# A change to a kernel

A Trainium2 kernel in raw Bass. Each change is traced through the code before it is run; then its result is given, and at the end why.

## The inputs

From the reference program:

~~~python
D_MODEL = 1024
BATCH = 1
SEQ = 1024
DEPTH = 1
DEC_BATCH = 8
DEC_SEQ = 8
PAST_LEN = 1024
PAGE_SIZE = 128
M_HEADS = 4
M_DQK = 128
M_DV = D_MODEL // M_HEADS
M_CHUNK = 64
A_HEADS = 16
A_KV = 4
A_HD = D_MODEL // A_HEADS
A_GROUP = A_HEADS // A_KV
WINDOW = 128
WIN_CACHE = min(WINDOW, PAST_LEN)
D_FF = 4 * D_MODEL
EPS = 1e-6
F_BIAS = 3.0
_SIZES = (M_HEADS * M_DQK, M_HEADS * M_DQK, M_HEADS * M_DV, M_HEADS * M_DV, M_HEADS, M_HEADS,
          A_HEADS * A_HD, A_KV * A_HD, A_KV * A_HD, D_MODEL, D_MODEL)
D_IN = 2 * M_HEADS * M_DQK + 2 * M_HEADS * M_DV + 2 * M_HEADS + A_HEADS * A_HD + 2 * A_KV * A_HD + 2 * D_MODEL
kernel_name = 'hybrid_mlstm_swa_sink_decoder_step'
_drawn_inputs = setup_inputs
def setup_inputs(seed: int = 0) -> dict:
    key = jax.random.key(seed)
    ks = jax.random.split(key, 20)
    nrm = lambda k, shape, scale: jax.random.normal(k, shape, jnp.float32) * scale
    b_i = nrm(ks[9], (DEPTH, M_HEADS), 0.1)
    b_f = F_BIAS + nrm(ks[10], (DEPTH, M_HEADS), 0.5)
    return {
        'x_prompt': nrm(ks[0], (BATCH, SEQ, D_MODEL), 1.0),
        'x_sample': nrm(ks[1], (DEC_BATCH, DEC_SEQ, D_MODEL), 1.0),
        'state_C': nrm(ks[2], (DEPTH, DEC_BATCH, M_HEADS, M_DQK, M_DV), 0.3),
        'state_n': nrm(ks[3], (DEPTH, DEC_BATCH, M_HEADS, M_DQK), 1.0),
        'state_m': jax.random.uniform(ks[4], (DEPTH, DEC_BATCH, M_HEADS), jnp.float32, -1.0, 1.0),
        'cache_k': nrm(ks[5], (DEPTH, DEC_BATCH, WIN_CACHE, A_KV, A_HD), 1.0),
        'cache_v': nrm(ks[6], (DEPTH, DEC_BATCH, WIN_CACHE, A_KV, A_HD), 1.0),
        'norm_attn': 1.0 + nrm(ks[7], (DEPTH, D_MODEL), 0.02),
        'w_in': nrm(ks[8], (DEPTH, D_MODEL, D_IN), D_MODEL ** -0.5),
        'b_gate': jnp.concatenate([b_i, b_f], axis=-1),
        'mlstm_norm': 1.0 + nrm(ks[11], (DEPTH, M_HEADS * M_DV), 0.02),
        'sinks': nrm(ks[12], (DEPTH, A_HEADS), 0.5),
        'w_out': nrm(ks[13], (DEPTH, D_MODEL, D_MODEL), D_MODEL ** -0.5),
        'norm_mlp': 1.0 + nrm(ks[14], (DEPTH, D_MODEL), 0.02),
        'w_up': nrm(ks[15], (DEPTH, D_MODEL, D_FF), D_MODEL ** -0.5),
        'w_down': nrm(ks[16], (DEPTH, D_FF, D_MODEL), D_FF ** -0.5),
        'norm_final': 1.0 + nrm(ks[17], (D_MODEL,), 0.02),
    }
def setup_inputs(seed=0):
    import zlib
    import numpy as np
    out = dict(_drawn_inputs(seed))
    spreads = {}
    factors = {'mlstm_norm': 21.572, 'sinks': 200.0, 'norm_mlp': 9.047, 'norm_final': 23.528}
    for name, (base, spread) in spreads.items():
        noise = np.random.default_rng([zlib.crc32(name.encode()), seed]).standard_normal(out[name].shape)
        drawn = base * np.exp(spread * noise) if base else spread * noise
        out[name] = __import__('jax').numpy.asarray(drawn.astype(out[name].dtype))
    for name, factor in factors.items():
        out[name] = (out[name] * factor).astype(out[name].dtype)
    return out
~~~

## The kernel

This version passes the check below. Parts that the changes do not touch are left out, as marked.

~~~python
from contextlib import ExitStack
import concourse.bass as bass
from concourse import mybir
F32 = mybir.dt.float32
F32R = mybir.dt.float32r
I32 = mybir.dt.int32
ALU = mybir.AluOpType
ACT = mybir.ActivationFunctionType
P = 128
D = 1024
SEQ = 1024
NSEQ = 8
DSEQ = 8
T = SEQ + NSEQ * DSEQ
NT = (T + P - 1) // P
KT = D // P
MH = 4
DK = 128
DV = 256
VA = DV + 1
HD = 64
NKV = 4
GRP = 4
# ... lines 24 to 28 left out
C_MK = C_MQ + MH * DK
C_MV = C_MK + MH * DK
# ... lines 31 to 37 left out
WCOLS = 256
BLK = KT * (WCOLS + 8)
# ... lines 40 to 42 left out
NG = FF // WCOLS
def rows_of(i):
    return P if i < NT - 1 else T - P * (NT - 1)
# ... lines 46 to 53 left out
BLOCKS = block_list()
# ... lines 55 to 57 left out
    return NT if BLOCKS[b][0] in NATURAL else 2 * len(CHUNKS)
FIRST_UNIT = [sum(n_units(x) for x in range(b)) for b in range(NPROJ + 1)]
PROJ_UNITS = FIRST_UNIT[NPROJ]
OUT_UNITS = 4 * NT
# ... lines 62 to 72 stand in the diff
HT = SEQ // 2
HB = HT // P
HD2 = D // 2
LAST = NG - 1
A11, A12, A22, A21, S1, S2, S3, S4 = 0, 1, 2, 3, 3, 4, 5, 6
B11, B12, B21, B22, T1, T2, T3, T4 = range(8)
PLACE = ["P1 0", "P5 0", "P5 1", "P1 1", "P5 2", "P5 3", "P1 2", "N 0", "N 1", "P1 3", "P7 0", "P7 1", "P7 2", "P2 0",
         "P7 3", "P6 0", "P6 1", "P2 1", "P6 2", "P6 3", "P4 0", "P2 2", "P4 1", "P4 2", "P4 3", "P2 3",
         "P3 0", "P3 1", "P3 2", "P3 3"]
BY_POOL = [x for x in PLACE if x[:2] in ("P1", "P2")]
BY_DVE = [x for x in PLACE if x[:2] not in ("P1", "P2")]
DN_UNITS, DN_READS, DN_COPIES = len(PLACE), len(BY_DVE), len(BY_POOL)
# ... lines 85 to 89 left out
def hid_parts(g, u):
# ... lines 91 to 96 left out
    else:
        if c0 < HT:
            out.append((A11 * HT + c0, c0, min(cn, HT - c0)))
        if isinstance(g, int) and g == LAST and c0 + cn > HT:
            lo = max(c0, HT)
# ... lines 102 to 108 left out
    n, out, at = sum(slots), [], 0
# ... lines 110 to 112 left out
        at = upto
# ... lines 114 to 122 left out
    out, at = [], 1
# ... lines 124 to 154 left out
GATES = {}
# ... lines 156 to 159 left out
def layer_kernel(nc, x_prompt, x_sample, state_C, state_n, state_m, cache_k, cache_v, norm_attn, w_in, b_gate,
# ... lines 161 to 166 left out
    def y_rows(i):
        return y_prompt[0, i * P:(i + 1) * P, :] if i < NT - 1 else ys_flat
    w_in_k = w_in[0].rearrange("(k p) c -> p k c", p=P)
# ... lines 170 to 175 left out
    with ctx:
        def scope_alloc(stack):
            def alloc(name, shape, dt=F32):
                return stack.enter_context(nc.sbuf_tensor(name, shape, dt))
            return alloc
        sb = scope_alloc(ctx)
        def sem(name):
            return ctx.enter_context(nc.semaphore(name))
        bank = [ctx.enter_context(nc.psum_tensor(f"bank{n}", [P, 512], F32)) for n in range(8)]
        ident = sb("ident", [P, P])
        with ExitStack() as s:
            kout = scope_alloc(s)("kout", [P, 2, NKV * HD])
        gain_b = sb("gain_b", [P, D])
        with ExitStack() as s:
            raw = scope_alloc(s)("raw", [P, 2, BLK])
        w_lo = sb("w_lo", [P, 2, BLK], F32R)
        w_hi = sb("w_hi", [P, 2, BLK], F32R)
        xT_hi = sb("xT_hi", [P, KT, T], F32R)
        xT_lo = sb("xT_lo", [P, KT, T], F32R)
        stat = sb("stat", [P, 3, NT])
        rstd = sb("rstd", [P, 3, NT])
        neghalf = sb("neghalf", [P, 2])
        mnorm = sb("mnorm", [P, KT])
        sink_b = sb("sink_b", [P, 16])
        sink_s = sb("sink_s", [P, 1])
        with ExitStack() as s:
            a = scope_alloc(s)
            x2 = a("x2", [P, NT, D])
            with ExitStack() as s2:
                a2 = scope_alloc(s2)
                ybuf = a2("ybuf", [P, 2, D])
                junk2 = a2("junk2", [P, D])
            e5 = a("e5", [P, 4, HD2])
            e6 = a("e6", [P, 4, HD2])
            e1 = a("e1", [P, 4, HD2])
            hf = a("hf", [P, 2, T])
            a_hi = a("a_hi", [P, 7 * HT], F32R)
            with ExitStack() as s2:
                sf = scope_alloc(s2)("sf", [P, 7, HT])
            a_lo = a("a_lo", [P, 7 * HT], F32R)
            smp = a("smp", [P, 2, 2 * NS], F32R)
            t_hi = a("t_hi", [P, 4 * HD2], F32R)
            with ExitStack() as s2:
                tf = scope_alloc(s2)("tf", [P, 4 * HD2])
            t_lo = a("t_lo", [P, 4 * HD2], F32R)
            relu = a("relu", [P, 2, 384])
        sig = sb("sig", [P, 2, 384])
        with ExitStack() as s:
            a = scope_alloc(s)
            xin = a("xin", [P, 3, D])
            xn = a("xn", [P, 2, D])
            junk = a("junk", [P, D])
        s = ExitStack()
        with s:
            a = scope_alloc(s)
            hT = a("hT", [P, KT, T])
# ... lines 232 to 246 left out
            with ExitStack() as s2:
                a2 = scope_alloc(s2)
# ... lines 249 to 266 left out
        with ExitStack() as s:
            a = scope_alloc(s)
            a("under_hT", [P, KT, T])
            avn = a("avn", [P, NT, NKV * HD])
            akT = a("akT", [P, 2, T])
            aqT = a("aqT", [P, KT, T])
# ... lines 273 to 278 stand in the diff
                pT = a2("pT", [P, 2, 2, GRP * P])
                ast = a2("ast", [P, 2, 6, GRP])
            with ExitStack() as s2:
                a2 = scope_alloc(s2)
                kc = a2("kc", [P, 2, NKV * HD])
                vc = a2("vc", [P, 2, NKV * HD])
                kcT = a2("kcT", [P, 2, 2, P])
                sprob = a2("sprob", [P, 2, 192])
                spT = a2("spT", [P, 2, P])
                o2 = a2("o2", [P, P])
                qsmp = a2("qsmp", [P, 2, NSEQ, GRP, DSEQ])
# ... lines 290 to 295 stand in the diff
        gain_in = sem("gain_in")
        const_in = sem("const_in")
        consts = sem("consts")
        norm_sq = sem("norm_sq")
        norm_rs = sem("norm_rs")
        norm_xn = sem("norm_xn")
        norm_tp = sem("norm_tp")
# ... lines 303 to 307 left out
        free_v = sem("free_v")
        act_chain = sem("act_chain")
        dve_chain = sem("dve_chain")
        pool_chain = sem("pool_chain")
# ... lines 312 to 371 left out
        ss_v = sem("ss_v")
# ... lines 373 to 377 left out
        sg_use = sem("sg_use")
        mg_hi = sem("mg_hi")
        mg_lo = sem("mg_lo")
# ... lines 381 to 384 left out
        lo_done = sem("lo_done")
# ... lines 386 to 389 left out
        s_f = sem("s_f")
# ... lines 391 to 393 left out
        c_added = sem("c_added")
        joined = sem("joined")
        y_out = [sem(f"y_out{n}") for n in range(2)]
        folded = sem("folded")
        folded_in = sem("folded_in")
        y_rdy = sem("y_rdy")
# ... lines 400 to 405 left out
        def part_cols(b, half):
            n = BLK if b == 0 else KT * WCOLS
            return slice(0, n) if half is None else slice(half * (n // 2), (half + 1) * (n // 2))
        def mq(p, hh, at):
            return hT[:, p * GRP + hh, at]
        def mk(p, hh, at):
            return hT[:, p * GRP + 2 + hh, at]
# ... lines 413 to 419 stand in the diff
            return v.rearrange("t (g c) -> t g c", g=GRP)
        def cols(i):
            return slice(i * P, i * P + rows_of(i))
# ... lines 423 to 429 left out
        def out_ring(m):
            return 8 if m < 3 * NT else 4
# ... lines 432 to 441 left out
        def read(g, n):
            return g * DN_READS + (OUT_UNITS + n)
        def score_bank(u, half):
# ... lines 445 to 463 stand in the diff
            def load_block(b):
                kind = BLOCKS[b][0]
                if b >= 2:
                    sp.wait_ge(*done_before(b - 2))
                r = raw[:, b % 2, 0:KT * WCOLS].rearrange("p (k c) -> p k c", k=KT)
# ... lines 469 to 476 stand in the diff
                    sp.dma_start(r, w_in_k[:, :, c0:c0 + WCOLS]).then_inc(raw_in[b % 2], 16)
                elif kind == "out":
                    cq = BLOCKS[b][1]
                    src = w_out[0].rearrange("(p h g c) n -> h p c g n", p=2, h=2, g=GRP)
                    for h in range(2):
                        for p in range(2):
                            sp.dma_start(r[64 * h:64 * h + 64, GRP * p:GRP * p + GRP, :],
                                         src[h, p, :, :, cq * WCOLS:(cq + 1) * WCOLS]).then_inc(raw_in[b % 2], 16)
                else:
                    c0 = {"aq": C_AQ, "mo": C_MO, "ga": C_GA, "gb": C_GB}[kind]
                    _, p, gg = BLOCKS[b]
                    for h in range(2):
                        for g in range(2):
                            at = c0 + (2 * p + h) * 256 + (2 * gg + g) * HD
                            sp.dma_start(r[:, :, (2 * g + h) * HD:(2 * g + h + 1) * HD],
                                         w_in_k[:, :, at:at + HD]).then_inc(raw_in[b % 2], 16)
            def small(dst, src):
                sp.dma_start(dst, src, allow_slow_non_contiguous=True).then_inc(const_in, 16)
            def load_x(i):
                if i >= 3:
                    sp.wait_ge(norm_xn, i - 2)
# ... lines 498 to 504 stand in the diff
            small(bias_f[:, :], b_gate[0, MH:2 * MH].unsqueeze(1))
# ... lines 506 to 519 left out
            def store_gate_rows():
# ... lines 521 to 524 left out
                sp.dma_start(p_m[0].rearrange("b h -> h b"), m_out[:, NSEQ:NSEQ + 1],
                             allow_slow_non_contiguous=True).then_inc(out_dma, 16)
                sp.dma_start(s_m[0].rearrange("b h -> h b"), m_out[:, 0:NSEQ],
                             allow_slow_non_contiguous=True).then_inc(out_dma, 16)
# ... lines 529 to 588 left out
            def fill(units):
                for b, u in units:
                    if u == 0:
                        load_block(b + 1)
# ... lines 593 to 655 left out
            def dn_dma(g):
                sp.dma_start(raw[:, 1, 0:2 * D].rearrange("p (k c) -> p k c", k=2),
                             w_dn_k[:, bass.ds(2 * g, 2), :]).then_inc(raw_in[1], 16)
# ... lines 659 to 662 left out
            with sp.Fori(1, NG) as g:
                sp.wait_ge(gemm_a, g * UP_UNITS + PROJ_UNITS)
                up_dma(g)
                sp.wait_ge(gemm_v, g * DN_UNITS + OUT_UNITS)
# ... lines 667 to 680 stand in the diff
            def tr(out, in_, rows):
                return nc.tensor.transpose(out, in_, ident[0:rows, 0:rows])
            def norm_transposes(t, src):
                i = t % NT
                rows = rows_of(i)
                pe.wait_ge(norm_xn, t + 1)
                for h in range(2):
                    n = 2 * t + h
                    if n >= 4:
                        pe.wait_ge(norm_lo, n - 3)
                    for k in range(4):
                        last = tr(bank[4 + n % 4][:, k * P:k * P + rows],
                                  src[0:rows, i % 2, (4 * h + k) * P:(4 * h + k + 1) * P], rows)
                    last.then_inc(norm_tp, 1)
# ... lines 695 to 706 stand in the diff
                        rhs = w_view(w, b, k)
                        out = bank[BANK_OF[n]][0:rows_of(u), 0:WCOLS + 8 if b == 0 else WCOLS]
# ... lines 709 to 817 left out
            def mlstm(p):
# ... lines 819 to 844 left out
                        fill(slots[x][-1])
# ... lines 846 to 860 stand in the diff
                if u >= 1:
                    pe.wait_ge(at_pc, u)
                for x in range(GRP):
                    last = tr(bank[6][:, x * P:(x + 1) * P], prob[:, u % 2, x, :], P)
                last.then_inc(at_t, 1)
            def at_values(pair):
# ... lines 867 to 872 left out
                for kb in range(2):
# ... lines 874 to 877 left out
                    if kb or i:
                        for half in range(2):
                            kv = 2 * p + half
# ... lines 881 to 911 left out
            def ss_values(b):
                pe.wait_ge(ss_te, b + 1)
# ... lines 914 to 922 stand in the diff
                    pe.wait_ge(ss_o, b)
                tr(bank[7][:, 0:P], o2[:, :], P).then_inc(ss_ot, 1)
            def prompt(p, fills):
                pe.wait_ge(free_a, ATT_FIRST + (ATT_UNITS[0] + ATT_UNITS[1] if p else 0))
                if p:
                    pe.wait_ge(ss_te, NSEQ)
# ... lines 929 to 944 stand in the diff
                for x, i in enumerate((NT - 2, NT - 1)):
# ... lines 946 to 954 left out
                for b in range(NSEQ):
# ... lines 956 to 961 left out
                    if b + 1 < NSEQ:
# ... lines 963 to 969 stand in the diff
                pe.wait_ge(consts, 4)
# ... lines 971 to 973 left out
            def fill(units):
# ... lines 975 to 982 stand in the diff
                if u + 2 < NT:
                    norm_transposes(u + 2, xn)
# ... lines 985 to 993 left out
            for cq in range(4):
                b = NPROJ + cq
                pe.wait_ge(w_lo_done, b + 1)
                for i in range(NT):
                    m = NT * cq + i
                    if cq == 0:
                        pe.wait_ge(mg_lo, i + 1)
                    if m >= out_ring(m):
                        pe.wait_ge(free_v, m - out_ring(m) + 1)
# ... lines 1003 to 1009 stand in the diff
                    if cq == 3 and i >= 2:
                        norm_transposes(NT + i - 2, ybuf)
            def up_unit(g, u):
                tile, c = up_unit_of(g, u)
                c0, cn = CHUNKS[c]
                if not isinstance(g, int) or g:
                    name = PLACE[u - BANKS]
                    if name in BY_DVE:
                        pe.wait_ge(free_v, read(g, BY_DVE.index(name) + 1 - DN_READS))
                    else:
                        pe.wait_ge(free_c, g * DN_COPIES + (BY_POOL.index(name) + 1 - DN_COPIES))
                step = 0
# ... lines 1022 to 1139 left out
        def _(act):
            chain = [0]
            def link(ins):
                chain[0] += 1
                ins.then_inc(act_chain, 1)
                act.wait_ge(act_chain, chain[0])
            def split(b, half=None):
                act.wait_ge(raw_in[b % 2], RAW_AT[b])
                at = part_cols(b, half)
                nc.scalar.activation(w_hi[:, b % 2, at], raw[:, b % 2, at], ACT.Copy)\
                    .then_inc(w_hi_half if half == 0 else w_hi_done, 1)
# ... lines 1151 to 1157 left out
            def round_x(t):
                i = t % NT
                for h in range(2):
                    n = 2 * t + h
                    act.wait_ge(norm_tp, n + 1)
                    if t >= NT and h == 0:
                        act.wait_ge(gemm_v, 3 * NT + i + 1)
                    nc.scalar.activation(xT_hi[:, 4 * h:4 * h + 4, cols(i)], half_view(4 + n % 4, rows_of(i)),
                                         ACT.Copy).then_inc(norm_hi, 1)
# ... lines 1167 to 1273 left out
            def fill(units):
                for b, u in units:
                    read_unit(b, u)
                    if u in (SPLIT_AT, SPLIT_AT + 1):
                        split(b + 1, u - SPLIT_AT)
# ... lines 1279 to 1310 left out
            def at_copy(u):
                act.wait_ge(at_t, u + 1)
                if u >= 2:
                    act.wait_ge(at_v, u // 2)
                nc.scalar.activation(pT[:, u % 2, 0, :], bank[6][:, :], ACT.Copy).then_inc(at_pc, 1)
# ... lines 1316 to 1336 left out
            def ss_out(b):
                act.wait_ge(ss_ot, b + 1)
                for half in range(2):
                    at = slice(64 * half, 64 * half + 64)
                    src = bank[7][at, 0:P].rearrange("c (p h r) -> c p h r", p=2, h=2)[:, :, half, :]
                    dst = aqT[at, :, SEQ + b * DSEQ:SEQ + (b + 1) * DSEQ]
                    for p in range(2):
                        ins = nc.scalar.activation(dst[:, p * GRP:(p + 1) * GRP, :],
                                                   src[:, p, :].rearrange("c (g t) -> c g t", g=GRP), ACT.Copy)
# ... lines 1346 to 1363 stand in the diff
                act.wait_ge(ko_t, 2)
                nc.scalar.activation(kout[:, 0, :], bank[5][:, 0:256], ACT.Copy).then_inc(ko_e, 1)
                nc.scalar.activation(kout[0:64, 1, :], bank[6][0:64, 0:256], ACT.Copy).then_inc(ko_e, 1)
# ... lines 1367 to 1369 left out
                for b in range(NSEQ):
# ... lines 1371 to 1373 left out
                    if b >= 1:
                        ss_out(b - 1)
                    ss_pT(b)
# ... lines 1377 to 1390 stand in the diff
                if u + 3 < NT:
                    square_x(u + 3)
# ... lines 1393 to 1404 left out
            prompt_act(0, FILL_P0)
            sampled_act(FILL_SS)
# ... lines 1407 to 1416 stand in the diff
            split(NPROJ + 1)
            split(NPROJ + 2)
            split(NPROJ + 3)
            def split_mlp(raw_n, slot):
                act.wait_ge(raw_in[slot], raw_n)
                n = KT * WCOLS
                nc.scalar.activation(w_hi[:, slot, 0:n], raw[:, slot, 0:n], ACT.Copy).then_inc(w_hi_done, 1)
# ... lines 1424 to 1443 left out
            def read_up(g):
                sums = not isinstance(g, int) or g < LAST
# ... lines 1446 to 1497 left out
        def _(dve):
            chain = [0]
            def link(ins):
                chain[0] += 1
                ins.then_inc(dve_chain, 1)
                dve.wait_ge(dve_chain, chain[0])
            def split(b, half=None):
                if half == 0:
                    dve.wait_ge(w_hi_half, b - 1)
                else:
                    dve.wait_ge(w_hi_done, b + 1)
                at = part_cols(b, half)
                ins = nc.vector.tensor_tensor(w_lo[:, b % 2, at], raw[:, b % 2, at], w_hi[:, b % 2, at].bitcast(F32),
                                              ALU.subtract)
                if half != 0:
                    ins.then_inc(w_lo_done, 1)
            def normalise(t, src, dst, wait_slot):
                i = t % NT
                rows = rows_of(tile_of(t))
                dve.wait_ge(norm_rs, t + 1)
                wait_slot()
                return nc.vector.scalar_tensor_tensor(dst[0:rows, i % 2, :], src, rstd[0:rows, t // NT, i:i + 1],
                                                      gain_b[0:rows, :], ALU.mult, ALU.mult)
            def norm_tile(t, src, dst):
                def slot():
                    if t % NT >= 2:
                        dve.wait_ge(norm_tp, 2 * (t - 1))
                normalise(t, src, dst, slot).then_inc(norm_xn, 1)
            def rest_x(t):
                i = t % NT
                for h in range(2):
                    n = 2 * t + h
                    dve.wait_ge(norm_hi, n + 1)
                    out = xT_lo[:, 4 * h:4 * h + 4, cols(i)]
                    nc.vector.tensor_tensor(out, half_view(4 + n % 4, rows_of(i)),
                                            xT_hi[:, 4 * h:4 * h + 4, cols(i)].bitcast(F32),
                                            ALU.subtract).then_inc(norm_lo, 1)
# ... lines 1535 to 1639 left out
            def fill(units):
                for b, u in units:
                    if (b, u) in GATES:
                        gated(b, u)
                    if u in (SPLIT_AT, SPLIT_AT + 1):
                        split(b + 1, u - SPLIT_AT)
# ... lines 1646 to 1719 left out
            def ss_divide(b):
# ... lines 1721 to 1725 left out
                nc.vector.tensor_scalar(v, v, st[:, 5:6], None, ALU.mult).then_inc(ss_p, 1)
            def ss_gather(b):
                dve.wait_ge(ss_v, b + 1)
                if b >= 1:
                    dve.wait_ge(ss_ot, b)
                if b == 0:
                    link(nc.vector.memset(o2[:, :], 0.0))
# ... lines 1733 to 1739 stand in the diff
                at_mask(u0)
# ... lines 1741 to 1743 left out
                for n in range(HALF):
# ... lines 1745 to 1749 left out
                    else:
                        if n + 1 < HALF:
# ... lines 1752 to 1758 stand in the diff
                    ins = nc.vector.tensor_copy(qsmp[:, p, :, :, :].rearrange("c b g t -> c g b t"),
# ... lines 1760 to 1765 stand in the diff
                    fill(fills[2 * b + 1])
# ... lines 1767 to 1771 left out
            def gated(b, u):
                kind, p, gg = BLOCKS[b]
# ... lines 1774 to 1782 left out
                elif kind == "ga":
                    dve.wait_ge(sg_use, m - 5)
                    nc.vector.scalar_tensor_tensor(h, g, 1.0, h, ALU.add, ALU.mult).then_inc(sg_use, 1)
                else:
                    a = aqT[:, j, c0:c0 + cn]
                    dve.wait_ge(sg_use, 48)
                    dve.wait_ge(at_o, NB * (p + 1))
                    dve.wait_ge(ss_o, NSEQ)
                    link(nc.vector.scalar_tensor_tensor(a, g, 1.0, a, ALU.add, ALU.mult))
# ... lines 1792 to 1800 stand in the diff
                if i < NT:
                    norm_tile(i, xin[0:rows_of(i), i % 3, :], xn)
# ... lines 1803 to 1815 left out
            sampled_dve(FILL_SS)
# ... lines 1817 to 1825 stand in the diff
            def split_mlp(count, slot):
                dve.wait_ge(w_hi_done, count)
                n = KT * WCOLS
                nc.vector.tensor_tensor(w_lo[:, slot, 0:n], raw[:, slot, 0:n], w_hi[:, slot, 0:n].bitcast(F32),
                                        ALU.subtract).then_inc(w_lo_done if slot else up_lo, 1)
# ... lines 1831 to 1856 left out
            def rest_sum(n):
                at = slice(n * HT, (n + 1) * HT)
                nc.vector.tensor_tensor(a_lo[:, at], sf[:, n, :], a_hi[:, at].bitcast(F32), ALU.subtract).then_inc(s_l, 1)
            def hidden(g):
                sums = not isinstance(g, int) or g < LAST
                for u in range(UP_UNITS):
# ... lines 1863 to 1877 left out
                    ins.then_inc(lo_done, 1)
                    if u == 2:
                        if sums:
# ... lines 1881 to 1891 stand in the diff
                        nc.vector.tensor_tensor(t_lo[:, :], tf[:, :], t_hi[:, :].bitcast(F32),
                                                ALU.subtract).then_inc(t_l, 1)
                    if u == 4:
                        dve.wait_ge(s_h, g * 4 + 1)
                        dve.wait_ge(s_f, g * 4 + 2)
# ... lines 1897 to 1905 stand in the diff
                if first:
                    nc.vector.tensor_copy(v, src).then_inc(free_v, 1)
                else:
                    nc.vector.tensor_tensor(v, src, v, ALU.add).then_inc(free_v, 1)
            def half_of(i, half):
                return x2[:, i, half * HD2:(half + 1) * HD2]
            def collect(g):
                first = isinstance(g, int) and g == 0
                for q in range(4):
# ... lines 1915 to 1924 stand in the diff
                    add(g, f"P4 {q}", half_of(HB + q, 0))
                for q in range(4):
                    add(g, f"P3 {q}", half_of(q, 1))
            def accumulate(n):
                i = DN_ORDER[n]
                for half in range(2):
# ... lines 1931 to 1936 stand in the diff
                    dve.wait_ge(folded, half + 1)
                    v = x2[0:NS, NT - 1, half * 512:half * 512 + 512]
# ... lines 1939 to 1941 left out
            with dve.Fori(1, LAST) as g:
# ... lines 1943 to 1956 stand in the diff
            for n in range(2, NT):
# ... lines 1958 to 1964 left out
        def _(pool):
            chain = [0]
            def link(ins):
                chain[0] += 1
                ins.then_inc(pool_chain, 1)
                pool.wait_ge(pool_chain, chain[0])
# ... lines 1971 to 1976 left out
            def rms(t):
                rows = rows_of(tile_of(t))
# ... lines 1979 to 2101 left out
            def split_up(g):
                pool.wait_ge(w_hi_done, g * 2 + (B_MLP + 3))
                n = KT * WCOLS
                nc.gpsimd.tensor_tensor(w_lo[:, 0, 0:n], raw[:, 0, 0:n], w_hi[:, 0, 0:n].bitcast(F32),
                                        ALU.subtract).then_inc(up_lo, 1)
            def step(g):
                weight_sums(g)
                hidden_sums(g)
                for q in range(4):
                    add_product(g, f"P1 {q}")
                split_up(g)
                for q in range(4):
                    add_product(g, f"P2 {q}")
            pool.wait_ge(norm_xn, 2 * NT)
            pool.wait_ge(norm_sq, 2 * NT)
            nc.gpsimd.memset(e1[:, :, :], 0.0)
            lo, hi = x2[:, HB:2 * HB, 0:HD2], x2[:, HB:2 * HB, HD2:D]
            link(nc.gpsimd.tensor_tensor(lo, lo, hi, ALU.subtract))
# ... lines 2120 to 2129 stand in the diff
        "mlstm_norm", "sinks", "w_out", "norm_mlp", "w_up", "w_down", "norm_final"]
_OUTS = [(1, SEQ, D), (NSEQ, DSEQ, D), (1, 1, MH, DK, DV), (1, 1, MH, DK), (1, 1, MH),
# ... lines 2132 to 2149 left out
~~~

## The check

Each version is built for the chip and then run in the instruction-level simulator with its race detector on. The run must end, and the outputs must be finite and agree with the reference within bounds. A version can fail by a data race, a semaphore race, a deadlock, NaN or inf, wrong values, a read of memory that it has not written, or a refusal by the build. The simulator fills memory that was never written with NaN and refuses most reads of bytes that still belong to an earlier tile.

## Change 1, to the kernel above

~~~diff
--- before.py
+++ after.py
@@ -62,11 +62,12 @@
 B_MLP = len(BLOCKS)
 RING = 3
 SPLIT_AT = 3
+WARM = 14
 NB = SEQ // P
 MASKW = WIN + (2 * NSEQ - 1) * DSEQ
 UP_UNITS = 2 * len(CHUNKS)
 LAST_UNITS = 2 * NT
-DN_ORDER = [NT - 1] + list(range(NT - 1))
+DN_ORDER = [NT - 1, 0, 4, 1, 5, 2, 6, 3, 7]
 NS = NSEQ * DSEQ
 FIRST_ORDER = [(0, 0), (0, 1), (0, 2), (1, 1), (1, 2), (1, 0)]
 UP_ORDER = [(0, 1), (0, 2), (1, 1), (1, 2), (0, 0), (1, 0)]
@@ -273,6 +274,7 @@
             amask = a("amask", [P, P])
             nbig = a("nbig", [P, 1])
             smask = a("smask", [P, MASKW])
+            xm = a("xm", [P, 2, KT, P], F32R)
             with ExitStack() as s2:
                 a2 = scope_alloc(s2)
                 prob = a2("prob", [P, 2, GRP, P])
@@ -290,6 +292,8 @@
                 sst = a2("sst", [P, 2, 6])
         x_in = [sem(f"x_in{n}") for n in range(3)]
         raw_in = [sem(f"raw_in{n}") for n in range(2)]
+        raw_first = sem("raw_first")
+        w_first = sem("w_first")
         w_hi_done = sem("w_hi_done")
         w_hi_half = sem("w_hi_half")
         w_lo_done = sem("w_lo_done")
@@ -413,7 +417,7 @@
         def half_view(n, rows):
             return bank[n][:, :].rearrange("p (k t) -> p k t", t=P)[:, :, 0:rows]
         RAW_DMAS = [{"aq": 4, "mo": 4, "ga": 4, "gb": 4, "out": 4}.get(x[0], 1) for x in BLOCKS]
-        RAW_DMAS[0] = 2
+        RAW_DMAS[0] = 1
         RAW_AT = [16 * sum(RAW_DMAS[b % 2:b + 1:2]) for b in range(B_MLP)]
         RAW_ALL = RAW_AT[-2:]
         def by_group(v):
@@ -445,19 +449,6 @@
             return bank[2 + 2 * (u % 2) + half]
         def prev_count(u):
             return u + 1 - 2 * (at_unit(u)[1] + 1)
-        def join_first(engine, link, q):
-            two = slice(q, q + 2)
-            hi = x2[:, HB + q:HB + q + 2, HD2:D]
-            link(engine.tensor_tensor(e6[:, two, :], e6[:, two, :], e1[:, two, :], ALU.add))
-            engine.tensor_tensor(x2[:, two, 0:HD2], x2[:, two, 0:HD2], e1[:, two, :], ALU.add)
-            link(engine.tensor_tensor(hi, hi, e6[:, two, :], ALU.add))
-            link(engine.tensor_tensor(e6[:, two, :], e6[:, two, :], e5[:, two, :], ALU.add))
-        def join_second(engine, link, q):
-            two = slice(q, q + 2)
-            lo, hi = x2[:, HB + q:HB + q + 2, 0:HD2], x2[:, HB + q:HB + q + 2, HD2:D]
-            link(engine.tensor_tensor(lo, lo, hi, ALU.add))
-            engine.tensor_tensor(hi, hi, e5[:, two, :], ALU.add)
-            return engine.tensor_tensor(x2[:, two, HD2:D], x2[:, two, HD2:D], e6[:, two, :], ALU.add)
         block = ctx.enter_context(nc.Block())
         @block.sync
         def _(sp):
@@ -469,8 +460,10 @@
                 if b == 0:
                     r = raw[:, b % 2, 0:BLK].rearrange("p (k c) -> p k c", k=KT)
                     sp.dma_start(r[:, :, 0:8], w_in_k[:, :, C_GATE:C_GATE + 8],
-                                 allow_slow_non_contiguous=True).then_inc(raw_in[b % 2], 16)
-                    sp.dma_start(r[:, :, 8:], w_in_k[:, :, C_MV:C_MV + DV]).then_inc(raw_in[b % 2], 16)
+                                 allow_slow_non_contiguous=True).then_inc(raw_first, 16)
+                    sp.dma_start(r[:, 0:KT // 2, 8:], w_in_k[:, 0:KT // 2, C_MV:C_MV + DV]).then_inc(raw_first, 16)
+                    load_x(1)
+                    sp.dma_start(r[:, KT // 2:, 8:], w_in_k[:, KT // 2:, C_MV:C_MV + DV]).then_inc(raw_in[b % 2], 16)
                 elif kind in ("v", "mk", "mq", "av", "ak"):
                     c0 = {"v": C_MV, "mk": C_MK, "mq": C_MQ, "av": C_AV, "ak": C_AK}[kind]
                     c0 += WCOLS * (BLOCKS[b][1] if len(BLOCKS[b]) > 1 else 0)
@@ -498,7 +491,6 @@
                 sp.dma_start(xin[0:rows_of(i), i % 3, :], x_rows(i)).then_inc(x_in[i % 3], 16)
             load_x(0)
             sp.dma_start(gain_b[:, :], norm_attn[0].partition_broadcast(P)).then_inc(gain_in, 16)
-            load_x(1)
             load_block(0)
             load_x(2)
             small(bias_i[:, :], b_gate[0, 0:MH].unsqueeze(1))
@@ -667,14 +659,19 @@
                 dn_dma(g)
             sp.wait_ge(c_added, LAST * DN_COPIES)
             sp.dma_start(gain_b[:, :], norm_final.partition_broadcast(P)).then_inc(gain_in, 16)
-            for n, i in enumerate(DN_ORDER):
+            *sooner, i = DN_ORDER
+            for n, t in enumerate(sooner):
                 sp.wait_ge(y_rdy, n + 1)
-                sp.dma_start(y_rows(i), ybuf[0:rows_of(i), n % 2, :]).then_inc(y_out[n % 2], 16)
+                sp.dma_start(y_rows(t), ybuf[0:rows_of(t), n % 2, :]).then_inc(y_out[n % 2], 16)
+            for half in range(2):
+                at = slice(half * 512, half * 512 + 512)
+                sp.wait_ge(y_rdy, NT + half)
+                sp.dma_start(y_rows(i)[:, at], ybuf[:, (NT - 1) % 2, at]).then_inc(y_out[(NT - 1) % 2], 16)
             sp.wait_ge(pc_out, 64)
             sp.wait_ge(cin_out[0], 2 * 16 * PAIRS)
             sp.wait_ge(cin_out[1], 2 * 16 * PAIRS)
             sp.wait_ge(out_dma, 16 * (2 * NSEQ + 2 + 2 + 2 * NSEQ))
-            sp.wait_ge(y_out[0], 16 * ((NT + 1) // 2))
+            sp.wait_ge(y_out[0], 16 * ((NT + 1) // 2 + 1))
             sp.wait_ge(y_out[1], 16 * (NT // 2))
         @block.tensor
         def _(pe):
@@ -695,12 +692,18 @@
             PASSES = ((w_hi, xT_hi), (w_hi, xT_lo), (w_lo, xT_hi))
             def proj_unit(b, u):
                 n = FIRST_UNIT[b] + u
+                if n == 0:
+                    pe.wait_ge(w_first, 1)
                 if BANK_BEFORE[n] is not None:
                     pe.wait_ge(free_a, BANK_BEFORE[n] + 1)
-                if u == 0:
+                if u == 0 and n:
                     pe.wait_ge(w_hi_done, b + 1)
                 for step in range(3 * KT):
                     (w, x), k = PASSES[step // KT], step % KT
+                    if n == 0 and step == KT // 2:
+                        pe.wait_ge(w_hi_done, 1)
+                    if n == 0 and step == 2 * KT:
+                        norm_transposes(1, xn)
                     if u == 0 and step == 2 * KT:
                         pe.wait_ge(w_lo_done, b + 1)
                     if BLOCKS[b][0] in NATURAL:
@@ -846,15 +849,16 @@
                 ml_transposes(s0 + NT - 1)
             def at_scores(u):
                 i, p, gg = at_unit(u)
-                lo = 0 if i else P
                 if u >= 2:
                     pe.wait_ge(at_e, u - 1)
                 for g in range(2):
-                    for half in range(2):
-                        at = slice(64 * half, 64 * half + 64)
-                        out = score_bank(u, half)[:, g * 256 + lo:g * 256 + 256]
-                        last = nc.tensor.matmul(out, aqT[at, p * GRP + 2 * gg + g, cols(i)],
-                                                akT[at, p, (i - 1) * P + lo:(i + 1) * P], start=True, stop=True)
+                    for qb in range(2):
+                        k0, k1 = (64 * qb if i else P), 192 + 64 * qb
+                        for half in range(2):
+                            at, q = slice(64 * half, 64 * half + 64), slice(64 * qb, 64 * qb + 64)
+                            last = nc.tensor.matmul(score_bank(u, half)[q, g * 256 + k0:g * 256 + k1],
+                                                    aqT[at, p * GRP + 2 * gg + g, i * P + 64 * qb:i * P + 64 * qb + 64],
+                                                    akT[at, p, (i - 1) * P + k0:(i - 1) * P + k1], start=True, stop=True)
                 last.then_inc(at_s, 1)
             def at_transposes(u):
                 pe.wait_ge(at_p, u + 1)
@@ -914,9 +918,13 @@
                 pe.wait_ge(vc_in[b % 2], 16 * (b // 2 + 1))
                 if b >= 1:
                     pe.wait_ge(ss_o2, b)
-                nc.tensor.matmul(bank[6][:, 0:256], spT[:, 0, :], vc[:, b % 2, :], start=True, stop=False)
-                nc.tensor.matmul(bank[6][:, 0:256], spT[0:64, 1, :], avn[0:64, NT - 1, :], start=False,
-                                 stop=True).then_inc(ss_v, 1)
+                for x in range(2):
+                    for kv in range(NKV):
+                        rows, at = slice(32 * kv, 32 * kv + 32), slice(kv * HD, kv * HD + HD)
+                        p_kv = spT[0:64 if x else P, x, rows]
+                        v_kv = avn[0:64, NT - 1, at] if x else vc[:, b % 2, at]
+                        last = nc.tensor.matmul(bank[6][rows, 0:HD], p_kv, v_kv, start=(x == 0), stop=(x == 1))
+                last.then_inc(ss_v, 1)
             def ss_outputs(b):
                 pe.wait_ge(ss_o2, b + 1)
                 if b >= 1:
@@ -929,16 +937,15 @@
                 u0 = p * HALF
                 at_scores(u0)
                 at_scores(u0 + 1)
+                if p:
+                    ss_outputs(NSEQ - 1)
                 fill(fills[0])
                 for n in range(HALF):
                     u = u0 + n
                     if n + 2 < HALF:
                         at_scores(u + 2)
-                        at_transposes(u)
-                        fill(fills[n + 1])
-                    else:
-                        fill(fills[n + 1])
-                        at_transposes(u)
+                    at_transposes(u)
+                    fill(fills[n + 1])
                     if n % 2:
                         at_values(u // 2)
             def sampled(fills):
@@ -963,7 +970,6 @@
                         ss_scores(b + 1)
                     fill(fills[2 * b + 2])
                     ss_values(b)
-                ss_outputs(NSEQ - 1)
             def attention():
                 pe.wait_ge(ml_te, 2 * S_PER)
                 pe.wait_ge(ml_sc, 2 * PAIRS)
@@ -975,8 +981,9 @@
                 for b, u in units:
                     proj_unit(b, u)
             pe.wait_ge(consts, 1)
+            for x in range(WARM):
+                nc.tensor.matmul(bank[3][:, 0:P], ident[:, :], ident[:, :], start=True, stop=True)
             norm_transposes(0, xn)
-            norm_transposes(1, xn)
             for u in range(NT):
                 pe.wait_ge(norm_lo, 2 * (u + 1))
                 proj_unit(0, u)
@@ -1003,7 +1010,8 @@
                     step = 0
                     for k in range(KT):
                         for w, x in PASSES:
-                            last = nc.tensor.matmul(bank[m % out_ring(m)][0:rows_of(i), 0:WCOLS], x[:, k, cols(i)],
+                            lhsT = x[:, k, cols(i)] if i else xm[:, int(x is xT_lo), k, :]
+                            last = nc.tensor.matmul(bank[m % out_ring(m)][0:rows_of(i), 0:WCOLS], lhsT,
                                                     w_view(w, b, k), start=(step == 0), stop=(step == 3 * KT - 1))
                             step += 1
                     last.then_inc(gemm_v, 1)
@@ -1346,18 +1354,17 @@
                 ins.then_inc(ss_o, 1)
             def prompt_act(p, fills):
                 u0 = p * HALF
+                if p:
+                    ss_out(NSEQ - 1)
                 at_exps(u0)
                 at_exps(u0 + 1)
                 fill(fills[0])
                 for n in range(HALF):
                     u = u0 + n
+                    at_copy(u)
                     if n + 2 < HALF:
-                        at_copy(u)
                         at_exps(u + 2)
-                        fill(fills[n + 1])
-                    else:
-                        fill(fills[n + 1])
-                        at_copy(u)
+                    fill(fills[n + 1])
                     if n % 2:
                         at_out(u // 2)
             def sampled_act(fills):
@@ -1377,14 +1384,16 @@
                     if b + 1 < NSEQ:
                         ss_exps(b + 1)
                     fill(fills[2 * b + 2])
-                ss_out(NSEQ - 1)
             def square_x(i):
                 act.wait_ge(x_in[i % 3], 16 * (i // 3 + 1))
                 square(i, xin[0:rows_of(i), i % 3, :], junk)
             square_x(0)
+            act.wait_ge(raw_first, 32)
+            nc.scalar.activation(w_hi[:, 0, part_cols(0, 0)], raw[:, 0, part_cols(0, 0)], ACT.Copy).then_inc(w_first, 1)
+            round_x(0)
             square_x(1)
-            round_x(0)
-            split(0)
+            act.wait_ge(raw_in[0], RAW_AT[0])
+            nc.scalar.activation(w_hi[:, 0, part_cols(0, 1)], raw[:, 0, part_cols(0, 1)], ACT.Copy).then_inc(w_hi_done, 1)
             square_x(2)
             round_x(1)
             for u in range(NT):
@@ -1407,10 +1416,11 @@
             prompt_act(1, FILL_P1)
             *before, last = units_of(*GB_BLOCKS)
             fill(before)
+            act.wait_ge(sg_use, len(GATES) - 2)
+            nc.scalar.activation(xm[:, 0, :, :], hT[:, :, cols(0)], ACT.Copy).then_inc(mg_hi, 1)
+            fill([last])
             act.wait_ge(gemm_a, PROJ_UNITS)
-            for i in range(NT):
-                if i == 1:
-                    fill([last])
+            for i in range(1, NT):
                 if i % 3 == 0:
                     act.wait_ge(sg_use, len(GATES) - 2 + i // 3)
                 nc.scalar.activation(xT_hi[:, :, cols(i)], hT[:, :, cols(i)], ACT.Copy).then_inc(mg_hi, 1)
@@ -1733,7 +1743,7 @@
                 for kv in range(NKV):
                     at = slice(32 * kv, 32 * kv + 32)
                     half = kv % 2
-                    ins = nc.vector.tensor_copy(o2[at, 64 * half:64 * half + 64], bank[6][at, kv * HD:(kv + 1) * HD])
+                    ins = nc.vector.tensor_copy(o2[at, 64 * half:64 * half + 64], bank[6][at, 0:HD])
                 ins.then_inc(ss_o2, 1)
             def prompt_dve(p, fills):
                 u0 = p * HALF
@@ -1752,7 +1762,6 @@
                             at_divide(u + 1)
                         fill(fills[n + 1])
             def sampled_dve(fills):
-                fill(fills[0])
                 dve.wait_ge(free_a, FIRST_UNIT[17])
                 dve.wait_ge(at_v, NB)
                 for p in range(2):
@@ -1760,6 +1769,7 @@
                                                 aqT[:, p * GRP:(p + 1) * GRP, SEQ:T]
                                                 .rearrange("c g (b t) -> c g b t", t=DSEQ))
                 ins.then_inc(ss_q, 1)
+                fill(fills[0])
                 ss_mask(0)
                 ss_divide(0)
                 for b in range(NSEQ):
@@ -1792,9 +1802,15 @@
                     nc.vector.scalar_tensor_tensor(h, a, 0.5, h, ALU.mult, ALU.add).then_inc(sg_use, 1)
             dve.wait_ge(gain_in, 16)
             norm_tile(0, xin[:, 0, :], xn)
+            dve.wait_ge(w_first, 1)
+            at = part_cols(0, 0)
+            nc.vector.tensor_tensor(w_lo[:, 0, at], raw[:, 0, at], w_hi[:, 0, at].bitcast(F32), ALU.subtract)
+            rest_x(0)
             norm_tile(1, xin[:, 1, :], xn)
-            rest_x(0)
-            split(0)
+            dve.wait_ge(w_hi_done, 1)
+            at = part_cols(0, 1)
+            nc.vector.tensor_tensor(w_lo[:, 0, at], raw[:, 0, at], w_hi[:, 0, at].bitcast(F32),
+                                    ALU.subtract).then_inc(w_lo_done, 1)
             norm_tile(2, xin[:, 2, :], xn)
             rest_x(1)
             for i in range(3, NT + 1):
@@ -1817,9 +1833,11 @@
             prompt_dve(1, FILL_P1)
             *before, last = units_of(*GB_BLOCKS)
             fill(before)
-            for i in range(NT):
-                if i == 1:
-                    fill([last])
+            dve.wait_ge(mg_hi, 1)
+            nc.vector.tensor_tensor(xm[:, 1, :, :], hT[:, :, cols(0)], xm[:, 0, :, :].bitcast(F32),
+                                    ALU.subtract).then_inc(mg_lo, 1)
+            fill([last])
+            for i in range(1, NT):
                 dve.wait_ge(mg_hi, i + 1)
                 nc.vector.tensor_tensor(xT_lo[:, :, cols(i)], hT[:, :, cols(i)], xT_hi[:, :, cols(i)].bitcast(F32),
                                         ALU.subtract).then_inc(mg_lo, 1)
@@ -1881,11 +1899,7 @@
                             dve.wait_ge(t_f, g * 4 + 4)
                         split_mlp(g * 2 + (B_MLP + 2), 1)
                     if not sums:
-                        if u == 0:
-                            dve.wait_ge(c_added, LAST * DN_COPIES)
-                            join_first(nc.vector, link, 0)
-                        elif u == 1:
-                            join_second(nc.vector, link, 0)
+                        join(u)
                         continue
                     if u == 3:
                         dve.wait_ge(t_h, g + 1)
@@ -1897,9 +1911,17 @@
                         rest_sum(S1)
                         dve.wait_ge(s_h, g * 4 + 3)
                         rest_sum(S3)
-                if sums:
-                    dve.wait_ge(s_f, g * 4 + 4)
-                    rest_sum(S2)
+            def join(u):
+                lo, hi = x2[:, HB:2 * HB, 0:HD2], x2[:, HB:2 * HB, HD2:D]
+                if u == 0:
+                    dve.wait_ge(c_added, LAST * DN_COPIES)
+                    link(nc.vector.tensor_tensor(e6[:, :, :], e6[:, :, :], e1[:, :, :], ALU.add))
+                elif u == 1:
+                    nc.vector.tensor_tensor(x2[:, 0:HB, 0:HD2], x2[:, 0:HB, 0:HD2], e1[:, :, :], ALU.add)
+                elif u == 3:
+                    link(nc.vector.tensor_tensor(hi, hi, e6[:, :, :], ALU.add))
+                elif u == 4:
+                    nc.vector.tensor_tensor(lo, lo, hi, ALU.add).then_inc(joined, 1)
             def add(g, name, v, first=False):
                 dve.wait_ge(gemm_v, made(g, name))
                 src = bank[2 + PLACE.index(name) % BANKS][:, :]
@@ -1915,10 +1937,12 @@
                     add(g, f"P5 {q}", e5[:, q, :], first)
                 add(g, "N 0", half_of(NT - 1, 0))
                 add(g, "N 1", half_of(NT - 1, 1))
+                dve.wait_ge(s_f, g * 4 + 4)
+                rest_sum(S2)
+                for q in range(4):
+                    add(g, f"P7 {q}", half_of(HB + q, 1))
                 dve.wait_ge(s_h, g * 4 + 4)
                 rest_sum(S4)
-                for q in range(4):
-                    add(g, f"P7 {q}", half_of(HB + q, 1))
                 for q in range(4):
                     add(g, f"P6 {q}", e6[:, q, :], first)
                 for q in range(4):
@@ -1931,6 +1955,8 @@
                     d = 2 * n + half
                     dve.wait_ge(gemm_v, LAST * DN_UNITS + OUT_UNITS + d + 1)
                     v = half_of(i, half)
+                    if half and i < NT - 1:
+                        dve.wait_ge(joined, i % HB + 2)
                     nc.vector.tensor_tensor(v, bank[2 + d % BANKS][:, :], v, ALU.add).then_inc(free_v, 1)
             def fold():
                 for half in range(2):
@@ -1943,14 +1969,21 @@
                 hidden(g)
                 collect(g)
             hidden(LAST)
-            dve.wait_ge(joined, 1)
             dve.wait_ge(gain_in, 48)
             def final(n):
                 i = DN_ORDER[n]
                 def slot():
                     if n >= 2:
                         dve.wait_ge(y_out[n % 2], 16 * (n // 2))
-                normalise(2 * NT + n, x2[0:rows_of(i), i, :], ybuf, slot).then_inc(y_rdy, 1)
+                if n < NT - 1:
+                    normalise(2 * NT + n, x2[0:rows_of(i), i, :], ybuf, slot).then_inc(y_rdy, 1)
+                    return
+                dve.wait_ge(norm_rs, 3 * NT)
+                slot()
+                for half in range(2):
+                    at = slice(half * 512, half * 512 + 512)
+                    nc.vector.scalar_tensor_tensor(ybuf[:, n % 2, at], x2[:, i, at], rstd[:, 2, n:n + 1], gain_b[:, at],
+                                                   ALU.mult, ALU.mult).then_inc(y_rdy, 1)
             accumulate(0)
             accumulate(1)
             fold()
@@ -2120,10 +2153,13 @@
             step(0)
             with pool.Fori(1, LAST) as g:
                 step(g)
-            pool.wait_ge(free_v, read(LAST, 0))
-            pool.wait_ge(c_added, LAST * DN_COPIES)
-            join_first(nc.gpsimd, link, 2)
-            join_second(nc.gpsimd, link, 2).then_inc(joined, 1)
+            pool.wait_ge(joined, 1)
+            pool.wait_ge(lo_done, LAST * UP_UNITS + UP_UNITS)
+            for q in range(HB):
+                lo, hi = x2[:, q, HD2:D], x2[:, HB + q, HD2:D]
+                link(nc.gpsimd.tensor_tensor(e6[:, q, :], e6[:, q, :], e5[:, q, :], ALU.add))
+                nc.gpsimd.tensor_tensor(lo, lo, e6[:, q, :], ALU.add)
+                nc.gpsimd.tensor_tensor(hi, hi, e5[:, q, :], ALU.add).then_inc(joined, 1)
             for t in range(2 * NT, 3 * NT):
                 rms(t)
 _INS = ["x_prompt", "x_sample", "state_C", "state_n", "state_m", "cache_k", "cache_v", "norm_attn", "w_in", "b_gate",
~~~

### Trace

1. The main hunks, roughly in diff order.
 - Constants: `WARM`; `DN_ORDER` becomes 8,0,4,1,5,2,6,3,7.
 - `xm` (8192 B) enters the attention scope. `raw_first` and `w_first` are added, and `RAW_DMAS[0]` becomes 1. The join helpers go.
 - SP: block 0 loads in three DMAs around `load_x(1)`, and the last y tile stores in two halves.
 - PE: unit 0 is staged; scores split by `qb`; `ss_values` tiled by `kv`; `ss_outputs(7)` moves to `prompt(1)`; warm matmuls go to bank 3; output tile 0 reads `xm`.
 - ACT: staged split, `ss_out(7)` moved, `at_copy` order, `xm[:,0]`.
 - DVE: o2 source columns, qsmp before `fill`, staged split, `xm[:,1]`, `join`, S2 and P7 order, `joined` waits, halved last `final`.
 - Pool: four per-q join steps.

2. Can block 0 be read before it lands? `part_cols(0, 0)` is 0:1056 of 2112, exactly four k rows of 264. ACT waits `raw_first` 32, which needs both DMAs in full. The second half waits `raw_in[0]` at 16, matching one DMA on that semaphore. The gate columns of all k were already covered by `raw_first`. Closed.

3. Does the start deadlock?
 - PE: transposes(0), `norm_lo` 2, `w_first` 1, steps 0–3, `w_hi_done` 1, steps 4–15, transposes(1) needing `norm_xn` 2, then `w_lo_done` 1.
 - ACT: first half, `round_x(0)` (needs transposes(0)), `square_x(1)`, second half.
 - DVE: tile 0, low half, `rest_x(0)`, tile 1, second low half.
 
 No wait points forward. Transposes(1) use banks 6 and 7 while the unit's group stays open elsewhere. The first low half has no increment, but DVE is strict FIFO and the second half's increment follows it. The warm matmuls read only `ident`, behind `consts`, and bank 3's next writer is PE itself.

4. Score tiling: are keys lost, or do row tiles collide? For local query t, window columns are t+1..t+128. qb=0 needs 1..191 and writes 0:192. qb=1 needs 65..255 and writes 64:256. For i=0 the ranges are 128:192 and 128:256. The two `half` row tiles go to different banks, as the Trainium skill's PSUM page demands, and the two `qb` outputs sit in different quadrants.
 Columns 192:256 of rows 0–63 and 0:64 of rows 64–127 now hold old PSUM. All of them are masked positions. Whether the mask overwrites them or adds to them is in left-out lines. `amask` of P by P with a one-column `nbig` fits a predicated overwrite, but the printed lines do not prove it.

5. `ss_values`: each `kv` writes rows 32kv..32kv+31, columns 0:64 of bank 6. x=0 starts and x=1 accumulates. The skill's PSUM page makes the clear per bank and quadrant, so the four open groups do not clear one another. Starts at 0/32/64/96 are legal column tiles. The o2 copy reads `bank[6][at, 0:HD]`, the same place.

6. Moved `ss_outputs(7)`: o2 shares bytes with pT. By sizes, o2 is at 8704–9216 of that scope, inside pT slot 1, which `at_copy` writes. ACT runs `ss_out(7)`, which waits `ss_ot` 8, before any `at_copy`, so PE's read is over. PE waits `ss_o2` 8 before reusing bank 6 in `at_transposes`. Bank 7 is read by ACT before the `at_pc` that later values need. Closed.
 For qsmp ahead of `fill(fills[0])`, `free_a` at `FIRST_UNIT[17]` must not count units of that fill. The list is left out.

7. `xm`: ACT writes it after `sg_use` reaches `len(GATES) - 2`, the threshold tile 0 had before. DVE waits `mg_hi` 1 and posts `mg_lo` 1; PE waits `mg_lo` 1. ACT and DVE run `fill([last])` only after these, and neither needs it for its wait. For i≥1 ACT still waits `gemm_a` at `PROJ_UNITS` before overwriting xT.
 Offsets: 3072+34816+9216+8704+34816+512+4+992 = 92132, so `xm` ends near 100324, over a_lo, smp and the head of t_hi. Pool enters MLP work behind `norm_xn` 2*NT, after all output tiles; a_lo follows the up units. Closed.

8. S2 and P7 order: low halves still come S1, S3, S2, S4. P5 uses S1 and P7 uses S3 by the usual Winograd pairing, and P6 still follows S2. PE meets P5, N and P7 before P6, so moving S2 behind six adds makes no visible cycle.

9. Join values: e6+=e1, `x2[:, 0:HB, 0:HD2]`+=e1, hi+=e6, lo+=hi, then per q e6+=e5, x2[q]+=e6, hi+=e5. The values are those of the old order. `joined`: DVE makes 1, Pool makes 2..5. Tile i half 1 waits i%4+2, so tiles 0 and 4 wait 2, tiles 3 and 7 wait 5. Pool cannot start before 1, so each value has one maker.

10. Removed `dve.wait_ge(joined, 1)`: ybuf occupies the same bytes as e5 (8192 B each), and junk2 those of e6 q=0,1. May `final(0)` write ybuf while Pool q=1..3 reads e5? `final` waits `norm_rs` 2*NT+1, and Pool issues `rms` only after all four q steps. Each Q7 core runs Pool work in order, so completion of that increment follows the e5 reads. Closed for ybuf.
 junk2: the third squares on ACT run before `norm_rs`. If they write junk2 after only `joined` 2, Pool's q=1 update of e6 is unordered with them. Their destination and waits are left out, so this stays a possibility.

11. Last tile: `y_rdy` reaches 8, then 9 and 10; SP waits 9 and 10. `y_out[0]` gets 4+2 increments of 16, 96 in all, equal to 16*(5+1). Slot 0 waits 64 at n=8. `rstd[:, 2, 8:9]` matches t%NT=8. Tile 7 has all 128 rows.

12. Weighing. No printed line fails on every schedule. The riskiest new access is the late Pool use of e5 and e6. For ybuf it is closed by `for t in range(2*NT, 3*NT): rms(t)` standing after the join loop. The junk2 overlap would be a data race; stale score columns would be NaN or wrong values. Both depend on unprinted lines. The forecast is a pass with real doubt, a data race being next likeliest.

Verdict before the run: it passes the check (chance of passing: 60 in 100).

### Result

The version failed with a data race.

~~~text
RaceCondition: Single-core race (core 0)
WRITE(junk2) without proper synchronization with prior op READ(e6) which is Pool instruction #449, but this WRITE is only synchronized with Pool instructions through #447.
Prior Instruction I-12873 :  PL TensorTensor wait:S[pool_chain]>=48 out=[dt.float32@x2_set+1536:[[9216, 128], [1, 512]]] in=[dt.float32@x2_set+1536:[[9216, 128], [1, 512]], dt.float32@e6_set+512:[[2048, 128], [1, 512]]] op=AluOpType.add 
Current Instruction I-10089 : ACT Activation wait:S[norm_sq]>=18 out=[dt.float32@junk2_set:[[1024, 64], [1, 1024]], dt.float32@stat_set+18:[[27, 64], [1, 1]]] in=[dt.float32@x2_set+8192:[[9216, 64], [1, 1024]], 0, 1, 0] func=ActivationFunctionType.Square  update:S[norm_sq]++1
~~~

## Trying a fix

Step 10's junk2 possibility is the fault. Pool #449 is the q=1 `lo` add reading `e6[:, 1, :]`; #447 is the q=0 `hi` add, `joined` 2. The Activation is tile 8's 64-row square. Tile 0's half-1 wait must cover `joined` 3, since junk2 spans only q=0,1.

~~~diff
--- before.py
+++ after.py
@@ -1957,5 +1957,5 @@
                     v = half_of(i, half)
                     if half and i < NT - 1:
-                        dve.wait_ge(joined, i % HB + 2)
+                        dve.wait_ge(joined, max(i % HB + 2, 3))
                     nc.vector.tensor_tensor(v, bank[2 + d % BANKS][:, :], v, ALU.add).then_inc(free_v, 1)
             def fold():
~~~

Tile 8's square inherits only `joined` 2, likely from DVE's tile 0 half-1 wait. Raising that wait to 3 orders both e6 quarters before junk2 on the same path. Pool needs only `joined` 1 and `lo_done` to reach 3, so no wait cycle forms, and later increments follow the counted ones. The ybuf writes remain behind `norm_rs`. The residual risk is an unprinted ACT wait, or another fault that the run had not reached. Chance of passing: 84 in 100.

The patched version passed the check.

The run confirms that tile 0's `joined` 3 wait reaches the ACT square, a path inferred through left-out lines; it proves nothing of a chip, where the patched version was not run. The patch cures the race. "must cover" is too strong: a separate wait for `joined` 3 on ACT before tile 8's square would order the same bytes. The patch gives up the overlap of Pool's q=1 with tile 0's half-1 add and with the DVE work queued behind that add, `fold()` included.

## Why change 1 failed

The deciding rule is the Trainium skill's big-picture page's: engines run independently, and unsynchronised access by two of them to the same memory is a real hazard.

Before the change `dve.wait_ge(joined, 1)` came after Pool's whole join, and DVE's own half preceded it, so what DVE released afterwards was behind every use of e6. A chip can be harmed, as squares may enter the join of x2.

The trace in hindsight. Step 10 found the pair and then let it go: "so this stays a possibility". It proved `ybuf` safe through `norm_rs`, but the squares come before `norm_rs`, as the step itself says.

The printed code allowed a firmer finding. The diff adds no printed ACT wait in the final phase, and an unchanged ACT wait on `joined` could ask for at most the old total of 1, which DVE now posts before Pool's loop starts. The removed DVE wait was the visible guard for later users of e6's bytes, while the new waits before `fold()` reach only 2 of 5.

Step 12 rightly called the late Pool use of e5 and e6 the riskiest new access, but it left the `junk2` overlap to unprinted lines and forecast a pass.

Step 4's doubt about stale score columns is not borne out in the simulator: the patched version keeps those lines and passed. The byte sums in steps 6 and 7 and the counts in steps 9 and 11 recount correctly.

To carry over. When one wait for a whole join becomes per-tile waits, list every buffer that shares bytes with the join's operands, scratch outputs such as `junk2` included, and check that every later writer is ordered after the last piece of the join on those bytes.
